# Up projection of the conv FFN: low-order weight products deferred by one step and interleaved with the next step's high-order products, across call boundaries

A Trainium2 kernel in Tile, reviewed for correctness before it was run.

## The reference

~~~python
import jax, jax.numpy as jnp
from jax import lax
import numpy as np
D_MODEL = 2048
BATCH = 1
SEQ = 256
DEPTH = 1
GRID_W = 64
CTX_LEN = 256
HEAD_DIM = 128
N_Q_HEADS = 16
N_KV_HEADS = 4
Q_PER_KV = N_Q_HEADS // N_KV_HEADS
WINDOW = 128
BLOCK = 128
ROPE_THETA = 10000.0
GLA_HEADS = 4
GLA_DK = D_MODEL // 2 // GLA_HEADS
GLA_DV = D_MODEL // GLA_HEADS
GLA_LOWRANK = 16
GLA_GATE_NORM = 16.0
GLA_CHUNK = 64
D_FF = 5632
CONV_W = 3
EPS = 1e-6
ATTN_WIDTH = N_Q_HEADS * HEAD_DIM
KV_WIDTH = N_KV_HEADS * HEAD_DIM
GLA_K_WIDTH = GLA_HEADS * GLA_DK
GLA_V_WIDTH = GLA_HEADS * GLA_DV
IN_SPLITS = (ATTN_WIDTH, KV_WIDTH, KV_WIDTH, GLA_K_WIDTH, GLA_K_WIDTH, GLA_V_WIDTH, GLA_V_WIDTH,
             GLA_LOWRANK, GLA_LOWRANK, D_MODEL, D_MODEL)
IN_WIDTH = sum(IN_SPLITS)
kernel_name = "hybrid_swa_gla_convffn_prefix_dit"
def rms_norm(x, g):
    xf = x.astype(jnp.float32)
    y = xf * lax.rsqrt(jnp.mean(xf * xf, axis=-1, keepdims=True) + EPS)
    return (y * g.astype(jnp.float32)).astype(x.dtype)
def modulate(x, g, shift, scale):
    return rms_norm(x, g) * (1 + scale) + shift
def split_heads(a, n_heads):
    return a.reshape(*a.shape[:-1], n_heads, -1)
def axial_rope_angles(n):
    rows = n // GRID_W
    row = jnp.repeat(jnp.arange(rows), GRID_W)
    col = jnp.tile(jnp.arange(GRID_W), rows)
    n_freq = HEAD_DIM // 4
    inv = ROPE_THETA ** (-jnp.arange(n_freq, dtype=jnp.float32) / n_freq)
    ang = jnp.concatenate([row[:, None] * inv, col[:, None] * inv], axis=-1)
    return jnp.cos(ang), jnp.sin(ang)
def apply_rope(x, cos, sin):
    half = HEAD_DIM // 2
    x1, x2 = x[..., :half].astype(jnp.float32), x[..., half:].astype(jnp.float32)
    c, s = cos[None, :, None, :], sin[None, :, None, :]
    return jnp.concatenate([x1 * c - x2 * s, x2 * c + x1 * s], axis=-1).astype(x.dtype)
def gqa_scores(q5, k):
    return jnp.einsum("bqhgd,bkhd->bhgqk", q5, k).astype(jnp.float32) * (HEAD_DIM ** -0.5)
def attend_with_sink(parts, sink_g):
    sink_b = sink_g[None, :, :, None]
    m = sink_b
    for s, _ in parts:
        m = jnp.maximum(m, s.max(axis=-1))
    denom = jnp.exp(sink_b - m)
    out = None
    for s, val in parts:
        p = jnp.exp(s - m[..., None])
        denom = denom + p.sum(axis=-1)
        o = jnp.einsum("bhgqk,bkhd->bqhgd", p, val.astype(jnp.float32))
        out = o if out is None else out + o
    return out / jnp.transpose(denom, (0, 3, 1, 2))[..., None]
def windowed_attention(q, k, v, k_ctx, v_ctx, sink):
    B, n = q.shape[:2]
    nb = n // BLOCK
    span = BLOCK + 2 * WINDOW
    pad = ((0, 0), (WINDOW, WINDOW), (0, 0), (0, 0))
    kp, vp = jnp.pad(k, pad), jnp.pad(v, pad)
    qb = jnp.swapaxes(q.reshape(B, nb, BLOCK, N_KV_HEADS, Q_PER_KV, HEAD_DIM), 0, 1)
    sink_g = sink.reshape(N_KV_HEADS, Q_PER_KV).astype(jnp.float32)
    s_ctx_all = None
    def block(args):
        qi, i = args
        start = i * BLOCK
        kw = lax.dynamic_slice_in_dim(kp, start, span, axis=1)
        vw = lax.dynamic_slice_in_dim(vp, start, span, axis=1)
        qpos = start + jnp.arange(BLOCK)
        kpos = start - WINDOW + jnp.arange(span)
        valid = ((jnp.abs(qpos[:, None] - kpos[None, :]) <= WINDOW)
                 & (kpos >= 0)[None, :] & (kpos < n)[None, :])
        s_lat = jnp.where(valid, gqa_scores(qi, kw), -jnp.inf)
        s_ctx = gqa_scores(qi, k_ctx)
        return attend_with_sink([(s_lat, vw), (s_ctx, v_ctx)], sink_g)
    o = lax.map(block, (qb, jnp.arange(nb)))
    return jnp.swapaxes(o, 0, 1).reshape(B, n, ATTN_WIDTH).astype(q.dtype)
def context_attention(q, k, v, sink):
    B, L = q.shape[:2]
    q5 = q.reshape(B, L, N_KV_HEADS, Q_PER_KV, HEAD_DIM)
    sink_g = sink.reshape(N_KV_HEADS, Q_PER_KV).astype(jnp.float32)
    o = attend_with_sink([(gqa_scores(q5, k), v)], sink_g)
    return o.reshape(B, L, ATTN_WIDTH).astype(q.dtype)
def gla_chunked(q, k, v, g, s0):
    B, T, H, _ = q.shape
    dv = v.shape[-1]
    nc = T // GLA_CHUNK
    def to_chunks(a):
        return jnp.transpose(a.reshape(B, nc, GLA_CHUNK, H, a.shape[-1]), (1, 0, 3, 2, 4)).astype(jnp.float32)
    causal = jnp.tril(jnp.ones((GLA_CHUNK, GLA_CHUNK), dtype=bool))[..., None]
    def step(S, inp):
        qc, kc, vc, gc = inp
        b = jnp.cumsum(gc, axis=2)
        b_last = b[:, :, -1:]
        o_inter = jnp.einsum("bhcd,bhde->bhce", qc * jnp.exp(b), S)
        rel = jnp.where(causal, b[:, :, :, None, :] - b[:, :, None, :, :], -jnp.inf)
        A = jnp.einsum("bhtd,bhsd,bhtsd->bhts", qc, kc, jnp.exp(rel))
        o = o_inter + jnp.einsum("bhts,bhse->bhte", A, vc)
        S = (jnp.exp(b_last[:, :, 0])[..., None] * S
             + jnp.einsum("bhsd,bhse->bhde", kc * jnp.exp(b_last - b), vc))
        return S, o
    S, o = lax.scan(step, s0, (to_chunks(q), to_chunks(k), to_chunks(v), to_chunks(g)))
    o = jnp.transpose(o, (1, 0, 3, 2, 4)).reshape(B, T, H, dv)
    return o.astype(v.dtype), S
def gla_final_state(k, v, g):
    b = jnp.cumsum(g.astype(jnp.float32), axis=1)
    w = jnp.exp(b[:, -1:] - b)
    return jnp.einsum("bthd,bthe->bhde", k.astype(jnp.float32) * w, v.astype(jnp.float32))
def flip(a):
    return a[:, ::-1]
def context_gla(q, k, v, gf, gb, need_out):
    if need_out:
        s0 = jnp.zeros((q.shape[0], GLA_HEADS, GLA_DK, GLA_DV), jnp.float32)
        of, sf = gla_chunked(q, k, v, gf, s0)
        ob, sb = gla_chunked(flip(q), flip(k), flip(v), flip(gb), s0)
        return sf, sb, of + flip(ob)
    return gla_final_state(k, v, gf), gla_final_state(flip(k), flip(v), flip(gb)), None
def latent_gla(q, k, v, gf, gb, sf, sb):
    of, _ = gla_chunked(q, k, v, gf, sf)
    ob, _ = gla_chunked(flip(q), flip(k), flip(v), flip(gb), sb)
    return of + flip(ob)
def project_heads(h, w_in, q_norm, k_norm, w_gate_f, b_gate_f, w_gate_b, b_gate_b):
    offs = np.cumsum(IN_SPLITS)[:-1].tolist()
    qa, ka, va, qb, kb, vb, rb, lrf, lrb, gate_a, gate_b = jnp.split(h @ w_in, offs, axis=-1)
    qa = rms_norm(split_heads(qa, N_Q_HEADS), q_norm)
    ka = rms_norm(split_heads(ka, N_KV_HEADS), k_norm)
    va = split_heads(va, N_KV_HEADS)
    qb = split_heads(qb, GLA_HEADS) * (GLA_DK ** -0.5)
    kb = split_heads(kb, GLA_HEADS)
    vb = split_heads(vb, GLA_HEADS)
    gf = split_heads(jax.nn.log_sigmoid((lrf @ w_gate_f + b_gate_f).astype(jnp.float32)) / GLA_GATE_NORM, GLA_HEADS)
    gb = split_heads(jax.nn.log_sigmoid((lrb @ w_gate_b + b_gate_b).astype(jnp.float32)) / GLA_GATE_NORM, GLA_HEADS)
    return qa, ka, va, qb, kb, vb, rb, gf, gb, gate_a, gate_b
def merge_branches(o_attn, o_gla, rb, gate_a, gate_b, gla_norm, w_attn_o, w_gla_o, w_out):
    B, T = o_attn.shape[:2]
    y_att = o_attn @ w_attn_o
    y_gla = (rms_norm(o_gla, gla_norm).reshape(B, T, GLA_V_WIDTH) * jax.nn.silu(rb)) @ w_gla_o
    return (jax.nn.sigmoid(gate_a) * y_att + jax.nn.sigmoid(gate_b) * y_gla) @ w_out
def conv_ffn(h, w_up, conv_w, conv_b, w_down):
    T = h.shape[1]
    u = h @ w_up
    up = jnp.pad(u, ((0, 0), (CONV_W // 2, CONV_W // 2), (0, 0)))
    u = sum(up[:, j:j + T] * conv_w[j] for j in range(CONV_W)) + conv_b
    a, g = jnp.split(u, 2, axis=-1)
    return (jax.nn.silu(a) * g) @ w_down
def setup_inputs(seed: int = 0) -> dict:
    key = jax.random.key(seed)
    ks = jax.random.split(key, 24)
    D, L = D_MODEL, DEPTH
    def nrm(k, shape, s):
        return jax.random.normal(k, shape, jnp.float32) * s
    return {
        "x": nrm(ks[0], (BATCH, SEQ, D), 1.0),
        "c": nrm(ks[1], (BATCH, D), 1.0),
        "ctx": nrm(ks[2], (BATCH, CTX_LEN, D), 1.0),
        "c_ctx": nrm(ks[3], (D,), 1.0),
        "w_mod": nrm(ks[4], (L, D, 6 * D), 0.5 * D ** -0.5),
        "b_mod": nrm(ks[5], (L, 6 * D), 0.02),
        "g_mix": 1.0 + nrm(ks[6], (L, D), 0.05),
        "w_in": nrm(ks[7], (L, D, IN_WIDTH), D ** -0.5),
        "q_norm": 1.0 + nrm(ks[8], (L, HEAD_DIM), 0.05),
        "k_norm": 1.0 + nrm(ks[9], (L, HEAD_DIM), 0.05),
        "attn_sink": nrm(ks[10], (L, N_Q_HEADS), 0.5),
        "w_gate_f": nrm(ks[11], (L, GLA_LOWRANK, GLA_K_WIDTH), GLA_LOWRANK ** -0.5),
        "b_gate_f": nrm(ks[12], (L, GLA_K_WIDTH), 0.1),
        "w_gate_b": nrm(ks[13], (L, GLA_LOWRANK, GLA_K_WIDTH), GLA_LOWRANK ** -0.5),
        "b_gate_b": nrm(ks[14], (L, GLA_K_WIDTH), 0.1),
        "gla_norm": 1.0 + nrm(ks[15], (L, GLA_DV), 0.05),
        "w_attn_o": nrm(ks[16], (L, ATTN_WIDTH, D), ATTN_WIDTH ** -0.5),
        "w_gla_o": nrm(ks[17], (L, GLA_V_WIDTH, D), GLA_V_WIDTH ** -0.5),
        "w_out": nrm(ks[18], (L, D, D), D ** -0.5),
        "g_ffn": 1.0 + nrm(ks[19], (L, D), 0.05),
        "w_up": nrm(ks[20], (L, D, 2 * D_FF), D ** -0.5),
        "conv_w": nrm(ks[21], (L, CONV_W, 2 * D_FF), CONV_W ** -0.5),
        "conv_b": nrm(ks[22], (L, 2 * D_FF), 0.02),
        "w_down": nrm(ks[23], (L, D_FF, D), D_FF ** -0.5),
    }
def reference(x, c, ctx, c_ctx, w_mod, b_mod, g_mix, w_in, q_norm, k_norm, attn_sink,
              w_gate_f, b_gate_f, w_gate_b, b_gate_b, gla_norm, w_attn_o, w_gla_o, w_out,
              g_ffn, w_up, conv_w, conv_b, w_down):
    n = x.shape[1]
    cos, sin = axial_rope_angles(n)
    for l in range(DEPTH):
        last = l == DEPTH - 1
        mod_x = jnp.split((jax.nn.silu(c) @ w_mod[l] + b_mod[l])[:, None, :], 6, axis=-1)
        mod_c = jnp.split((jax.nn.silu(c_ctx) @ w_mod[l] + b_mod[l])[None, None, :], 6, axis=-1)
        proj = lambda h: project_heads(h, w_in[l], q_norm[l], k_norm[l],
                                       w_gate_f[l], b_gate_f[l], w_gate_b[l], b_gate_b[l])
        qa, ka, va, qb, kb, vb, rb, gf, gb, gate_a, gate_b = proj(modulate(x, g_mix[l], mod_x[0], mod_x[1]))
        qa, ka = apply_rope(qa, cos, sin), apply_rope(ka, cos, sin)
        cqa, cka, cva, cqb, ckb, cvb, crb, cgf, cgb, cgate_a, cgate_b = proj(
            modulate(ctx, g_mix[l], mod_c[0], mod_c[1]))
        o_attn = windowed_attention(qa, ka, va, cka, cva, attn_sink[l])
        sf, sb, o_gla_c = context_gla(cqb, ckb, cvb, cgf, cgb, need_out=not last)
        o_gla = latent_gla(qb, kb, vb, gf, gb, sf, sb)
        x = x + mod_x[2] * merge_branches(o_attn, o_gla, rb, gate_a, gate_b, gla_norm[l],
                                          w_attn_o[l], w_gla_o[l], w_out[l])
        x = x + mod_x[5] * conv_ffn(modulate(x, g_ffn[l], mod_x[3], mod_x[4]),
                                    w_up[l], conv_w[l], conv_b[l], w_down[l])
        if not last:
            o_attn_c = context_attention(cqa, cka, cva, attn_sink[l])
            ctx = ctx + mod_c[2] * merge_branches(o_attn_c, o_gla_c, crb, cgate_a, cgate_b, gla_norm[l],
                                                  w_attn_o[l], w_gla_o[l], w_out[l])
            ctx = ctx + mod_c[5] * conv_ffn(modulate(ctx, g_ffn[l], mod_c[3], mod_c[4]),
                                            w_up[l], conv_w[l], conv_b[l], w_down[l])
    return x
_drawn_inputs = setup_inputs
def setup_inputs(seed=0):
    import zlib
    import numpy as np
    out = dict(_drawn_inputs(seed))
    spreads = {}
    factors = {'b_mod': 2.771,
     'g_mix': 4.929,
     'q_norm': 8.0,
     'k_norm': 8.0,
     'attn_sink': 8.0,
     'w_gate_f': 3.885,
     'b_gate_f': 8.0,
     'w_gate_b': 4.315,
     'b_gate_b': 8.0,
     'gla_norm': 8.0,
     'g_ffn': 3.663,
     'conv_b': 8.0}
    for name, (base, spread) in spreads.items():
        noise = np.random.default_rng([zlib.crc32(name.encode()), seed]).standard_normal(out[name].shape)
        drawn = base * np.exp(spread * noise) if base else spread * noise
        out[name] = __import__('jax').numpy.asarray(drawn.astype(out[name].dtype))
    for name, factor in factors.items():
        out[name] = (out[name] * factor).astype(out[name].dtype)
    return out
~~~

## The kernel before

This version passed the check below.

Parts that the change does not touch are left out, as marked.

~~~python
from contextlib import ExitStack
import numpy as np
import concourse.bass as bass
import concourse.tile as tile
from concourse import mybir
F32 = mybir.dt.float32
F32R = mybir.dt.float32r
U8 = mybir.dt.uint8
AF = mybir.ActivationFunctionType
ALU = mybir.AluOpType
AX = mybir.AxisListType
PSUM = bass.MemoryType.PSUM
P = 128
D = 2048
T = 256
KT = D // P
HD = 128
GRID_W = 64
EPS = 1e-6
NEG = -3.0e38
ORDERED = (mybir.EngineType.PE, mybir.EngineType.DVE, mybir.EngineType.Activation)
QA, KA, VA, QB, KB, VB, RB = 0, 2048, 2560, 3072, 4096, 5120, 7168
LR, GA, GB = 9216, 9248, 11296
LEAD = 4
NCOL = 128 + 4 * 88 + 16
WARM = (1, 8, 4, 3, 8)
MODB = [(t, 1) for t in range(4)] + [(t, 2) for t in range(4, 16, 2)]
DFF = 5632
SCALE = HD ** -0.5
# ... lines 30 to 37 left out
def layer_kernel(ctx, tc, A, out):
    nc = tc.nc
    V, S, G, PE = nc.vector, nc.scalar, nc.gpsimd, nc.tensor
    pool = lambda *a, **k: ctx.enter_context(tc.tile_pool(*a, **k))
# ... lines 42 to 53 left out
    def M(name, shape, dt=F32):
        return big.tile(shape, dt, name=name, tag="M")
    def W2(tag, name, shape, dt=F32):
        return f2.tile(shape, dt, name=name, tag=tag, bufs=F2_BUFS[tag])
    def bank(name, shape=(P, 512), side=False):
        return ps.tile(list(shape), F32, name=name, tag="side" if side else "main", bufs=3 if side else 1)
    def split(hi, lo, src):
        S.activation(hi, src, AF.Copy)
        V.tensor_tensor(lo, src, hi.bitcast(F32), op=ALU.subtract)
    last, pin = [None], [None]
    def mm(*a, **k):
        last[0] = PE.matmul(*a, **k).ins
    def after(i):
        if pin[0] is not None:
            tc.add_manual_dep(i.ins, pin[0].name, mybir.DependencyInfo(
                mybir.DependencyClass.NoSync, mybir.DependencyReason.DATA), reason="place among the products")
        return i
    V = Placed(V, after)
    S = Placed(S, after)
# ... lines 73 to 78 left out
    def in_order(start):
        before = {}
        for i in nc.cur_bb.bb.instructions[start:]:
            if i.engine in ORDERED:
                if i.engine in before:
                    tc.add_manual_dep(i, before[i.engine].name, mybir.DependencyInfo(
# ... lines 85 to 87 left out
    def load(dst, src):
        d = nc.sync.dma_start(dst, src).ins
        for g in gate:
            tc.add_manual_dep(d, g.name, mybir.DependencyInfo(
# ... lines 92 to 94 left out
        elif chain:
            tc.add_manual_dep(d, chain[-1].name, mybir.DependencyInfo(
# ... lines 97 to 100 left out
    cT = sm.tile([P, KT, 2], F32, name="cT", tag="t128", bufs=2)
    nc.scalar.dma_start(cT, A["k_cT"])
    sel = cst.tile([P, 34], F32, name="sel")
    nc.scalar.dma_start(sel, A["k_sel"])
    cols = cst.tile([P, NCOL], F32, name="cols")
    nc.scalar.dma_start(cols[:, 0:112], A["k_cols"][:, 0:112])
    ident = cst.tile([P, P], F32, name="ident")
    lmask = cst.tile([P, 7, P], U8, name="lmask")
    sink = cst.tile([P, 16], F32, name="sink")
    ones = cst.tile([P, P], F32, name="ones")
    cS = W2("fb", "cS", [P, KT, 32])
    ccol = cst.tile([P, KT], F32, name="ccol")
# ... lines 113 to 115 left out
    bsc1 = cst.tile([P, KT], F32, name="bsc1")
# ... lines 117 to 123 left out
    def flush():
        while later:
            later.pop(0)[1]()
    def tick():
        pin[0] = last[0]
# ... lines 129 to 135 left out
        if beside:
            beside[2] += beside[1]
            while beside[2] >= 1.0:
                beside[2] -= 1.0
                next(beside[0], None)
        pace()
        pin[0] = None
    def pace():
        bg_rate[1] += bg_rate[0]
        while bg_rate[1] >= 1.0 and bg_steps:
            bg_rate[1] -= 1.0
            bg_steps.pop(0)()
    opening = [True]
    def wload(src):
        n = src.shape[0] // P
        raw = wr.tile([P, 2, 512], F32, name="raw", tag="raw")
        load(raw[:, 0:n, :], src.rearrange("(c p) d -> p c d", p=P))
        return raw
    def wsplit(src, raw=None):
        raw = raw or wload(src)
        with tc.high_priority():
            hi = wh.tile([P, 2, 512], F32R, name="whi", tag="whi")
            lo = wh.tile([P, 2, 512], F32R, name="wlo", tag="wlo")
            n = src.shape[0] // P
            split(hi[:, 0:n, :], lo[:, 0:n, :], raw[:, 0:n, :])
        return hi, lo
    def proj_nat(w, r0, c0, kts, lhs, evac, get=wsplit, spare=0, banks=None):
        go = banks is None
        if go:
            banks = [bank("acm") if spare < 0 and i == 0 else bank("acx", side=True) if i < spare else
                     acc.tile([P, 512], F32, name="acc", tag="acc") for i in range(len(lhs))]
        for k0 in kts[::2]:
            tick()
            nk = min(2, kts[-1] + 1 - k0)
            hi, lo = get(w[r0 + k0 * P:r0 + (k0 + nk) * P, c0:c0 + 512])
            for i, l in enumerate(lhs):
                for k in range(nk):
                    kt = k0 + k
                    ahi, alo = l(kt)
                    mm(banks[i], ahi, hi[:, k, :], start=(go and kt == kts[0]), stop=False)
                    mm(banks[i], alo, hi[:, k, :], start=False, stop=False)
            if opening[0]:
                pace()
            for i, l in enumerate(lhs):
                for k in range(nk):
                    kt = k0 + k
                    mm(banks[i], l(kt)[0], lo[:, k, :], start=False, stop=(evac is not None and kt == kts[-1]))
        if evac is None:
            return banks
        for i in range(len(lhs)):
            evac(i, banks[i])
    def proj_T(w, c0, kts, rhs, evac, get=wsplit, banks=None, spare=(), fs=range(4)):
        n = len(rhs)
        per = 2 // n
        go = banks is None
        if go:
            banks = [bank("acx", side=True) if i in spare else acc.tile([P, 512], F32, name="acc", tag="acc")
                     for i in range(len(fs) // per)]
        for k0 in kts[::2]:
            tick()
            nk = min(2, kts[-1] + 1 - k0)
            hi, lo = get(w[k0 * P:(k0 + nk) * P, c0:c0 + 512])
            for part in range(2):
                if part and opening[0]:
                    pace()
                for f in fs:
                    for k in range(nk):
                        kt = k0 + k
                        w_ = (lo if part else hi)[:, k, f * P:(f + 1) * P]
                        for i, r in enumerate(rhs):
                            b = (f % per) if n == 1 else i
                            o = banks[f // per][:, b * T:(b + 1) * T]
                            ahi, alo = r(kt)
                            mm(o, w_, ahi, start=(go and kt == kts[0] and b == 0 and part == 0),
                                      stop=(evac is not None and kt == kts[-1] and part == 1), skip_group_check=True)
                            if part == 0:
                                mm(o, w_, alo, start=False, stop=False, skip_group_check=True)
        if evac is None:
            return banks
        for i in range(len(banks)):
            evac(i, banks[i])
    def proj_pair(w, c0, kts, pair, banks, evac):
        for k0 in kts[::2]:
            tick()
            nk = min(2, kts[-1] + 1 - k0)
            hi, lo = wsplit(w[k0 * P:(k0 + nk) * P, c0:c0 + 512])
            for f in range(4):
                for k in range(nk):
                    mm(banks[f], hi[:, k, f * P:(f + 1) * P], pair(k0 + k),
                              start=(k0 + k == kts[0]), stop=False, skip_group_check=True)
            for f in range(4):
                for k in range(nk):
                    mm(banks[f][:, 0:T], lo[:, k, f * P:(f + 1) * P], pair(k0 + k)[:, 0, :],
                              start=False, stop=(k0 + k == kts[-1]), skip_group_check=True)
        for f in range(4):
            evac(f, banks[f])
    ALL = list(range(KT))
    def mod_both(b):
        t0, n = MODB[b]
        w = 2 * n * P
        nk = 2048 // w
        src = A[f"k_wm{b}"]
        raws, a, tr = [], [], []
        def get(i):
            raw = M("mraw", [P, nk, w])
            load(raw, src[i].rearrange("p (k w) -> p k w", k=nk))
            raws.append(raw)
        def step(i):
            if i == 0:
                a.append(bank(f"pm{b}", (P, w), side=True))
            for k in range(nk):
                kt = i * nk + k
                q = 32 * (kt % 4)
                PE.matmul(a[0][q:q + 32, :], cS[:, kt, :], raws[i][:, k, :], start=(kt < 4), stop=(kt >= 12))
            if i == 16 // nk - 1:
                copy()
        def copy():
            tr.append(W2("fb", "mtr", [P, w]))
            S.activation(tr[0], a[0], AF.Copy)
        def fold():
            pc = bank(f"pcol{b}", (P, 2, n, 2))
            for part in range(2):
                for j in range(n):
                    PE.matmul(pc[:, part, j, :], tr[0][:, (part * n + j) * P:(part * n + j + 1) * P], sel[:, 0:2],
                              start=True, stop=True)
            for part, dst, add in ((0, shift1, bmod), (1, scale1, bsc1)):
                V.tensor_tensor(dst[:, :, t0:t0 + n], pc[:, part].rearrange("p n s -> p s n"),
                                add[:, t0:t0 + n].unsqueeze(1).to_broadcast([P, 2, n]), op=ALU.add)
            d = scale1[:, :, t0:t0 + n]
            V.tensor_tensor(d, d, gmix[:, t0:t0 + n].unsqueeze(1).to_broadcast([P, 2, n]), op=ALU.mult)
        n_ = 16 // nk
        return [lambda i=i: get(i) for i in range(n_)], [lambda i=i: step(i) for i in range(n_)] + [fold]
    pcl_side = [True]
    def matvec(parts, put=lambda fn: defer(3, fn)):
        seq = [(part, j, k0) for part in parts for j in range(part[4]) for k0 in range(0, KT, 2)]
        raws, a = {}, []
        def get(i):
            if i < len(seq) and i not in raws:
                (w, c0, _, _, _, _), j, k0 = seq[i]
                raws[i] = wload(w[k0 * P:k0 * P + 256, c0 + j * 512:c0 + (j + 1) * 512])
        def step(i):
            (_, _, vec, dst, _, b0), j, k0 = seq[i]
            get(i)
            get(i + 1)
            if k0 == 0:
                a[:] = [W2("mod", "macc", [P, 512])]
            raw = raws[i]
            for k in range(2):
                kt = k0 + k
                if kt == 0:
                    V.tensor_scalar(a[0], raw[:, 0, :], vec[:, 0:1], None, op0=ALU.mult)
                else:
                    V.scalar_tensor_tensor(a[0], raw[:, k, :], vec[:, kt:kt + 1], a[0],
                                           op0=ALU.mult, op1=ALU.add)
            if k0 == KT - 2:
                tr = W2("mod", "mtr", [P, 16, 32])
                V.transpose(tr.rearrange("p a c -> p (a c)"), a[0])
                rs = sm.tile([P, 16], F32, name="mrs", tag="mrs", bufs=2)
                V.tensor_reduce(rs, tr, op=ALU.add, axis=AX.X)
                def out():
                    pc = bank("pcl", (32, 16), side=pcl_side[0])
                    mm_b(pc, sel[:, 0:32], rs, start=True, stop=True)
                    pv = pc.rearrange("p (a b) -> p b a", b=4)
                    d = dst[:, 4 * j:4 * j + 4]
                    for b4 in range(4):
                        V.tensor_copy(d[32 * b4:32 * b4 + 32, :], pv[:, b4, :])
                    if b0 is not None:
                        V.tensor_tensor(d, d, bmod[:, b0 + j * 4:b0 + j * 4 + 4], op=ALU.add)
                put(out)
        return [lambda i=i: step(i) for i in range(len(seq))]
    def rows_from_cols(name, col):
        pt = bank("pt_" + name, (KT, P), side=True)
        turn_b(pt, col, ident)
        row = sm.tile([KT, P], F32, name="row", tag="t128", bufs=2)
        S.activation(row, pt, AF.Copy)
        d = dram.tile([KT, P], F32, name="d" + name)
# ... lines 312 to 315 left out
    shift1 = cst.tile([P, 2, KT], F32, name="shift1")
    scale1 = cst.tile([P, 2, KT], F32, name="scale1")
    shift2 = cst.tile([P, KT], F32, name="shift2")
    scale2 = cst.tile([P, KT], F32, name="scale2")
    gcol1 = cst.tile([P, KT], F32, name="gcol1")
    gcol2 = cst.tile([P, KT], F32, name="gcol2")
    s2w = cst.tile([P, 4], F32, name="s2w")
    def rms_scale(ss, n, shape):
        v = sm.tile(shape, F32, name="msq", tag="msq")
        r = sm.tile(shape, F32, name="rstd", tag="rstd")
        t = sm.tile(shape, F32, name="newt", tag="newt")
# ... lines 327 to 334 left out
    def token_rows(tag, name, cols):
        pr = bank("pr", (P, T), side=True)
        for t in range(2):
            dg = sm.tile([P, P], F32, name="dg", tag="t128", bufs=2)
# ... lines 339 to 350 left out
    def token_sum(s, q, to):
        x_ = xr[2 * s + q // 2][:, 4 * (q % 2):4 * (q % 2) + 4, :]
        sq = wr.tile([P, 4, T], F32, name="sq4", tag="raw")
        S.activation(sq, x_, AF.Square)
        V.tensor_tensor(sq[:, 0:2, :], sq[:, 0:2, :], sq[:, 2:4, :], op=ALU.add)
        for k in range(2):
            PE.matmul(to[:, s, :], ones[:, 0:P], sq[:, k, :], start=(s == 0 and q == 0 and k == 0),
                      stop=(q == 3 and k == 1), skip_group_check=True)
        warm(WARM[0])
    cold = []
    def warm(n):
        if not cold:
            cold.append(acc.tile([P, 512], F32, name="warm", tag="acc"))
        for _ in range(n):
            PE.matmul(cold[0][:, 0:P], ones[:, 0:P], ones[:, 0:P], start=True, stop=True)
    def token_factors(ps_):
        vt = wr.tile([P, 2, 2 * T], F32, name="vt", tag="raw")
# ... lines 368 to 376 left out
        V.tensor_tensor(rf, rf, t, op=ALU.mult)
        rrow1.extend(r[:, s, :] for s in range(2))
    def h_tok(s, t):
        return lambda kt: (hh[s][kt // 8][:, kt % 8, t * P:(t + 1) * P],
# ... lines 381 to 384 left out
    h_xc = h_x + [h_tok(1, 0), h_tok(1, 1)]
    def affine_split(hi, lo, xk, row, scale, shift):
        V.scalar_tensor_tensor(xk, xk, scale, row, op0=ALU.mult, op1=ALU.mult)
        S.activation(hi, xk, AF.Identity, bias=shift)
        V.scalar_tensor_tensor(lo, xk, shift, hi.bitcast(F32), op0=ALU.add, op1=ALU.subtract)
    def affine_hi(ss, t0, n):
        los = []
        for s in ss:
            for kt in range(t0, t0 + n):
                if kt % 8 == 0:
                    hh[s].append(M(f"h{s}{kt // 8}hi", [P, 8, T], F32R))
                    hl[s].append(M(f"h{s}{kt // 8}lo", [P, 8, T], F32R))
                xk = xr[2 * s + kt // 8][:, kt % 8, :]
                hi, lo = hh[s][kt // 8][:, kt % 8, :], hl[s][kt // 8][:, kt % 8, :]
                sh = shift1[:, s, kt:kt + 1]
                V.scalar_tensor_tensor(xk, xk, scale1[:, s, kt:kt + 1], rrow1[s], op0=ALU.mult, op1=ALU.mult)
                S.activation(hi, xk, AF.Identity, bias=sh)
                los.append((lo, xk, sh, hi))
        return los
    def affine_lo(los):
        for lo, xk, sh, hi in los:
            end = V.scalar_tensor_tensor(lo, xk, sh, hi.bitcast(F32), op0=ALU.add, op1=ALU.subtract)
        return end.ins
    def affine_group(ss, t0, n):
        return affine_lo(affine_hi(ss, t0, n))
    def add_to(dst, first):
        def evac(i, b):
            if first:
                S.activation(dst(i), b, AF.Copy)
            else:
                V.tensor_tensor(dst(i), dst(i), b, op=ALU.add)
        return evac
    hh, hl = [[], []], [[], []]
    mods = [mod_both(b) for b in range(len(MODB))]
    of_group = [[b for b, (t, _) in enumerate(MODB) if t0 <= t < t0 + n] for t0, n in groups]
    def prep(g):
# ... lines 421 to 431 left out
        for o in out:
            todo.append(lambda o=o, f=(rest.pop(0) if o[0] and rest else None): ((f and f()), o[1]()))
        return todo
    qb0 = [W2("fc", "qb0", [P, 512]) for _ in range(4)]
# ... lines 436 to 439 left out
    for gi, (t0, n) in enumerate(groups):
        run = ["Q", "K", "V"] if n == 1 else ["Q0", "Q1", "K", "V"]
        runs.append(run[::-1] if gi % 2 else run)
        if n == 1:
            chunks.extend([(t0, 0), (t0, 1)][::-1 if gi % 2 else 1])
        else:
            chunks.extend([w_in[t0 * P:t0 * P + 256, C0[b]:C0[b] + 512] for b in runs[-1]])
    loaded, ready = [], []
    def fetch(n=1):
        for _ in range(n):
            if not chunks:
                return
            src = chunks.pop(0)
            if isinstance(src, tuple):
                kt, p = src
                raw = wr.tile([P, 2, 512], F32, name="raw", tag="raw")
# ... lines 456 to 465 left out
    def halve_hi():
        if loaded:
            raw = loaded.pop(0)
            hi = wh.tile([P, 2, 512], F32R, name="whi", tag="whi")
            lo = wh.tile([P, 2, 512], F32R, name="wlo", tag="wlo")
            S.activation(hi, raw, AF.Copy)
            half.append((raw, hi, lo))
    def halve_lo():
        if half:
            raw, hi, lo = half.pop(0)
            V.tensor_tensor(lo, raw, hi.bitcast(F32), op=ALU.subtract)
            ready.append((hi, lo))
    def halve():
        halve_hi()
        halve_lo()
    def take(_=None):
        fetch()
        halve()
        return ready.pop(0)
    def take_one():
        pair = []
        def kv(i):
            def get(_):
                if not pair:
                    pair.append(ready.pop(0))
                return tuple(x[:, i:i + 1, :] for x in pair[0])
            return get
        return {"Q": lambda _: tuple(x.rearrange("p (o a) b -> p o (a b)", o=1) for x in ready.pop(0)),
                "K": kv(0), "V": kv(1)}
    opened = here()
# ... lines 496 to 500 left out
    ec = sm.tile([P, KT, 2], F32, name="ec", tag="t128", bufs=2)
# ... lines 502 to 543 left out
    for gi, (t0, n) in enumerate(groups):
        kts = ALL[t0:t0 + n]
        run = runs[gi]
        more = gi + 1 < len(groups)
# ... lines 548 to 557 left out
        if n == 1:
            t, n_ = groups[gi + 1]
            pm, fold = mods[gi + 1][1][:-1], mods[gi + 1][1][-1]
            los = []
            first_ = lambda t=t, n_=n_, los=los: los.extend(affine_hi((0, 1), t, n_))
            last_ = lambda los=los: affine_lo(los)
            idle = lambda: None
            wait = (2, 1, 1, 0)[gi]
            bg_steps.extend([idle] * wait + pm + [lambda: (fold(), halve_hi(), first_()), lambda: (last_(), halve_lo())])
            bg_steps.append(halve)
            bg_rate[:] = [1.0, 0.0]
        elif more:
            bg_steps.extend(prep(gi + 1))
            bg_rate[:] = [1.5 * len(bg_steps) / (2 * len(run)) + 0.01, 0.0]
        one = take_one()
        for b in run:
            keep = more and (b == "V" if gi % 2 == 0 else b[0] == "Q")
            banks = held.pop(b, None)
            if b == "Q0" and "Q" in held:
                q4 = held.pop("Q")
                banks, held["Q1"] = q4[0:2], q4[2:4]
            evac = None if keep else add_to(outs[b], b[0] not in done)
            get = one[b] if n == 1 else take
            if b == "V":
                r = proj_nat(w_in, 0, VB, kts, h_xc, evac, get, 2, banks)
            elif b == "K":
                r = proj_T(w_in, KB, kts, [h_all(0), h_all(1)], evac, get, banks)
            elif b == "Q":
                r = proj_T(w_in, QB, kts, [h_all(0)], evac, get, banks, (2, 3), (4, 5, 6, 7, 0, 1, 2, 3))
            else:
                r = proj_T(w_in, C0[b], kts, [h_all(0)], evac, get, banks, (0, 1) if b == "Q1" else ())
            if keep:
                held[b] = r
            elif b != "Q0" or "Q1" not in run[run.index(b):]:
                done.add(b[0])
        while bg_steps:
            bg_steps.pop(0)()
    V.tensor_scalar(nbg, nbg, -1.0, None, op0=ALU.mult)
    in_order(opened)
    opening[0] = False
    chain.clear()
    wtm = M("wtm", [P, 1024])
# ... lines 600 to 610 left out
    for k4 in range(4):
        for s in range(2):
            for part in (hh, hl):
                for k in range(4):
                    kt = 4 * k4 + k
                    PE.matmul(pl[32 * k:32 * k + 32, s * T:(s + 1) * T], wlr[:, kt, :],
                              part[s][kt // 8][:, kt % 8, :].bitcast(F32),
                              start=(k4 == 0 and s == 0 and part is hh),
                              stop=(k4 == 3 and part is hl), skip_group_check=True)
    lrp = W2("fb", "lrp", [P, 512])
    S.activation(lrp, pl, AF.Copy)
# ... lines 622 to 631 left out
    ssg = sm.tile([P, 4, 2], F32, name="ssg", bufs=1)
# ... lines 633 to 638 left out
    def gla_A(h, kb, qb, res):
# ... lines 640 to 642 left out
        R = M("segs", [P, 4, 2, T])
        PF, SB, SX, PX = (R[:, i] for i in range(4))
# ... lines 645 to 663 left out
        at = sm.tile([P, 2, P], F32, name="at", tag="at", bufs=1)
# ... lines 665 to 722 left out
        tot = sm.tile([P, 2], F32, name="tot", tag="tot", bufs=2)
# ... lines 724 to 744 left out
        split(atc[0], atc[1], pa)
        res.extend((ats, atc))
    def gla_o(h, a, vh, vl):
        ats, atc = a
# ... lines 749 to 778 left out
    mods = [(w_mod, part * D, ccol, dst, 4, part * 16) for part, dst in
            ((2, gcol1), (3, shift2), (4, scale2), (5, gcol2))]
    bg_steps.extend(matvec(mods[:3], put_sum))
    bg_rate[:] = [0.3, 0.0]
    qbt = M("qb", [P, 8, T])
# ... lines 784 to 821 left out
    def norm_rope(b, r, t, tag):
# ... lines 823 to 826 left out
        s4 = sm.tile([P, 4], F32, name="s4", tag="s4")
# ... lines 828 to 841 left out
    def ka_evac(i, b):
# ... lines 843 to 848 left out
        defer(2 + i, turn)
    pcl_side[0] = False
    bg_rate[0] = 1.0
    proj_nat(w_in, 0, KA, ALL, h_xc, ka_evac)
    vah, val = v_block(VA, "va", 2)
    oh, ol = [], []
    def qa_block(g):
        qT = M("qT", [P, 2, 4, T], F32R)
        def evac(t, b):
            z = norm_rope(b, rq, t, "fc")
            def turn():
# ... lines 860 to 863 left out
            defer(2 + t, turn)
        proj_nat(w_in, 0, QA + g * 512, ALL, h_x, evac)
        return qT
    def attend(g, qT):
# ... lines 868 to 870 left out
        for t in range(2):
            mx = sm.tile([P, 4], F32, name="mx", tag="mx")
            es = sm.tile([P, 4], F32, name="es", tag="es")
            ds_ = sm.tile([P, 4], F32, name="ds", tag="ds")
            sc = []
            for h in range(4):
                qh, ql = (qT[:, i, h, t * P:(t + 1) * P] for i in range(2))
                pS = bank("pS", side=True)
                mm_b(pS, qh, kTh[:, g, :], start=True, stop=False)
                mm_b(pS, qh, kTl[:, g, :], start=False, stop=False)
                mm_b(pS, ql, kTh[:, g, :], start=False, stop=True)
                s_ = W2("fa", "s", [P, 512])
                V.tensor_tensor_reduce(out=s_, in0=pS, in1=amask[:, t, :], scale=1.0, scalar=NEG,
# ... lines 884 to 900 left out
            for k in range(4):
# ... lines 902 to 908 left out
                vk_h, vk_l = vah[:, k, g * P:(g + 1) * P], val[:, k, g * P:(g + 1) * P]
                mm_b(po, vk_h, th, start=(k == 0), stop=False)
                mm_b(po, vk_h, tl, start=False, stop=False)
                mm_b(po, vk_l, th, start=False, stop=(k == 3))
                if k in (1, 3):
                    yield
# ... lines 915 to 933 left out
    gl = [M(f"gl{i}", [P, 8, T], F32R) for i in range(2)]
    def to_T(src, hi, lo, j, t):
        pt = bank("pto", (P, 4, P), side=True)
        for k in range(4):
            turn_b(pt[:, k, :], src[:, k * P:(k + 1) * P], ident)
        q4 = slice((j % 2) * 4, (j % 2) * 4 + 4)
        split(hi[j // 2][:, q4, t * P:(t + 1) * P], lo[j // 2][:, q4, t * P:(t + 1) * P], pt)
    for j in range(4):
        def rb_evac(t, b, j=j):
# ... lines 943 to 948 left out
        proj_nat(w_in, 0, RB + j * 512, ALL, h_x, rb_evac)
    def tok(hi, lo, t):
        return lambda kt: (hi[kt // 8][:, kt % 8, t * P:(t + 1) * P],
                           lo[kt // 8][:, kt % 8, t * P:(t + 1) * P])
    sig = []
    mh = [M(f"mh{i}", [P, 8, T], F32R) for i in range(2)]
# ... lines 955 to 983 left out
    ss1 = sm.tile([P, 2, 4], F32, name="ss1", bufs=1)
    defer(4, lambda: V.scalar_tensor_tensor(scale2, scale2, 1.0, gffn, op0=ALU.add, op1=ALU.mult))
    bg_steps.extend(matvec([(w_up, 0, shift2, s2w, 1, None)], put_sum))
    bg_rate[:] = [0.4, 0.0]
    h2u, h2, rrow2 = [], [], []
    for j in range(4):
        def wo_evac(t, b, j=j):
# ... lines 991 to 995 left out
            def turn():
                pt = bank("ptx1", (P, 4, P), side=True)
                for k in range(4):
                    turn_b(pt[:, k, :], x1[t][:, j * 512 + k * P:j * 512 + (k + 1) * P], ident)
                dst = x1T[j // 2][:, (j % 2) * 4:(j % 2) * 4 + 4, t * P:(t + 1) * P]
                S.activation(dst, pt, AF.Copy)
                if t:
                    h2u.append(M(f"h2u{j}", [P, 4, 2, T], F32R))
                    for k in range(4):
                        kt = 4 * j + k
                        xk = x1T[kt // 8][:, kt % 8, :]
                        hi, lo = h2u[j][:, k, 0, :], h2u[j][:, k, 1, :]
                        S.activation(hi, xk, AF.Copy, scale=scale2[:, kt:kt + 1])
                        V.scalar_tensor_tensor(lo, xk, scale2[:, kt:kt + 1], hi.bitcast(F32),
                                               op0=ALU.mult, op1=ALU.subtract)
            defer(1 + t, turn)
        proj_nat(A["w_out"][0], 0, j * 512, ALL, [tok(mh, ml, 0), tok(mh, ml, 1)], wo_evac)
    def second_norm():
        s1 = sm.tile([P, 2], F32, name="s1", bufs=1)
        V.tensor_reduce(s1, ss1, op=ALU.add, axis=AX.X)
        r1 = rms_scale(s1, D, [P, 2])
        def rows():
            pr = bank("pr", (P, T), side=True)
            for t in range(2):
                dg = sm.tile([P, P], F32, name="dg", tag="t128", bufs=2)
                V.tensor_scalar(dg, ident, r1[:, t:t + 1], None, op0=ALU.mult)
                mm_b(pr[:, t * P:(t + 1) * P], ones[:, 0:P], dg, start=True, stop=True)
            rrow2.append(W2("fb", "rrow", [P, T]))
            S.activation(rrow2[0], pr, AF.Copy)
            h2.extend(M(f"h2{i}", [P, 4, 2, T], F32R) for i in range(4))
            for kt in range(KT):
                xk = x1T[kt // 8][:, kt % 8, :]
                affine_split(h2[kt // 4][:, kt % 4, 0, :], h2[kt // 4][:, kt % 4, 1, :], xk, rrow2[0],
                             scale2[:, kt:kt + 1], shift2[:, kt:kt + 1])
        defer(0, rows)
    defer(2, second_norm)
    up_stage.append(1)
    bg_rate[0] = 0.0
    def up_banks(side):
        if side:
            while sums and count[0] - sums[0][0] >= 4:
                defer(3, sums.pop(0)[1])
        two = [acc.tile([P, 512], F32, name="acc", tag="acc") for _ in range(2)]
        return two + [bank("accs", side=side or f) for f in range(2)]
    for half, blocks in enumerate((range(0, 6), range(6, 11))):
        n = len(blocks)
        ah, al = [], []
        for i, j in enumerate(blocks):
            if i % 2 == 0:
                ah.append(M("ah", [P, 8, T], F32R))
                al.append(M("al", [P, 8, T], F32R))
            if j == 1:
                bg_steps.extend(matvec(mods[3:], put_sum))
                bg_rate[:] = [0.45, 0.0]
            u = [[W2("fc", "u", [P, 2, T]) for _ in range(2)] for _ in range(2)]
            def up_evac(f, b, side, j=j, u=u, i=i, ah=ah, al=al):
                p_ = f // 2
                uu = u[side][p_]
                d = uu[:, f % 2, :]
                fi = side * 44 + j * 4 + f
                us = W2("fa", "us", [P, T])
                S.activation(us, b[:, T:2 * T], AF.Copy)
                V.tensor_tensor(us, b[:, 0:T], us, op=ALU.add)
                if j == 0 and side == 0:
                    V.tensor_tensor(us, us, rrow2[0], op=ALU.mult)
                    S.activation(us, us, AF.Identity, bias=s2w[:, f:f + 1])
                S.activation(d, us, AF.Identity, scale=cw1[:, fi:fi + 1], bias=cb[:, fi:fi + 1])
                V.scalar_tensor_tensor(d[:, 1:T], us[:, 0:T - 1], cw0[:, fi:fi + 1], d[:, 1:T],
                                       op0=ALU.mult, op1=ALU.add)
                V.scalar_tensor_tensor(d[:, 0:T - 1], us[:, 1:T], cw2[:, fi:fi + 1], d[:, 0:T - 1],
                                       op0=ALU.mult, op1=ALU.add)
                if f % 2 == 0:
                    return
                if side == 0:
                    S.activation(uu, uu, AF.Silu)
                else:
                    V.tensor_tensor(uu, uu, u[0][p_], op=ALU.mult)
                    q = slice((i % 2) * 4 + 2 * p_, (i % 2) * 4 + 2 * p_ + 2)
                    split(ah[i // 2][:, q, :], al[i // 2][:, q, :], uu)
            for side in range(2):
                hin = h2u if j == 0 and side == 0 else h2
                proj_pair(w_up, side * DFF + j * 512, ALL, lambda kt, hin=hin: hin[kt // 4][:, kt % 4, :, :],
                          up_banks(side), lambda f, b, side=side: up_evac(f, b, side))
        if half == 0:
            assert not bg_steps
            while sums:
                sums.pop(0)[1]()
            flush()
            gate2 = rows_from_cols("gate2", gcol2)
        for j in range(4):
            def dn_evac(t, b, j=j, half=half, gate2=gate2):
                js = slice(j * 512, (j + 1) * 512)
                y = W2("fc", "yd", [P, 512])
                V.tensor_tensor(y, b, gate2[:, js], op=ALU.mult)
                if half == 0:
                    V.tensor_tensor(x1[t][:, js], x1[t][:, js], y, op=ALU.add)
                else:
                    V.tensor_tensor(y, x1[t][:, js], y, op=ALU.add)
                    nc.sync.dma_start(out[0, t * P:(t + 1) * P, js], y)
            proj_nat(w_down, blocks[0] * 512, j * 512, list(range(n * 4)), [tok(ah, al, 0), tok(ah, al, 1)],
                     dn_evac)
def _consts():
    p = np.arange(P)
    ident = np.eye(P, dtype=np.float32)
    sel = np.zeros((P, 34), np.float32)
    sel[p, p % 32] = 1.0
    sel[:, 32] = p % 32 < 16
    sel[:, 33] = p % 32 >= 16
    lmask = np.zeros((P, 7, P), np.uint8)
    for lv in range(7):
        lmask[:, lv, :] = ((p[:, None] >> lv) ^ (p[None, :] >> lv)) == 1
    amask = np.zeros((P, 2, 512), np.float32)
    amask[:, 0, P:2 * P] = np.where(p[None, :] <= p[:, None], 0.0, NEG)
    amask[:, 1, 0:P] = np.where(p[None, :] >= p[:, None], 0.0, NEG)
    t = np.arange(T)
    n_freq = HD // 4
    inv = (np.float32(10000.0) ** (-np.arange(n_freq, dtype=np.float32) / np.float32(n_freq))).astype(np.float32)
    row = (t // GRID_W).astype(np.float32)
    col = (t % GRID_W).astype(np.float32)
    ang = np.concatenate([row[:, None] * inv, col[:, None] * inv], axis=1).astype(np.float32)
    c, s = np.cos(ang), np.sin(ang)
    tab = np.stack([np.concatenate([c, c], 1), np.concatenate([-s, s], 1)], axis=1).astype(np.float32)
    rope = np.ascontiguousarray(tab.reshape(2, P, 2, P).transpose(1, 0, 2, 3))
    return {"k_ident": ident, "k_sel": sel, "k_lmask": lmask,
            "k_amask": amask, "k_rope": rope}
def _layouts(i):
    f = lambda n: np.asarray(i[n], dtype=np.float32)
    col = lambda v: v.reshape(-1, P).T
    tokens = lambda v: v.T.reshape(2, 8, P, T).transpose(0, 2, 1, 3)
    out = {"k_xT": tokens(f("x")[0]), "k_cxT": tokens(f("ctx")[0]),
           "k_cT": np.stack([col(f("c")[0]), col(f("c_ctx"))], axis=2),
           "k_cols": np.concatenate([col(f(n)[0]) for n in ("b_mod", "g_mix", "g_ffn")]
                                    + [col(f("conv_w")[0, j]) for j in range(3)]
                                    + [col(f(n)[0]) for n in ("conv_b", "b_gate_f", "b_gate_b")], axis=1),
           "k_wlr": f("w_in")[0][:, LR:LR + 32].reshape(KT, P, 32).transpose(1, 0, 2)}
    wm = f("w_mod")[0][:, 0:2 * D].reshape(KT, P, 2, D)
    for b, (t0, n) in enumerate(MODB):
        w = 2 * n * P
        nk = 2048 // w
        blk = wm[:, :, :, t0 * P:(t0 + n) * P].reshape(KT // nk, nk, P, w)
        out[f"k_wm{b}"] = blk.transpose(0, 2, 1, 3).reshape(KT // nk, P, 2048)
    return out
_INS = ["x", "w_mod", "w_in", "q_norm", "k_norm", "attn_sink",
        "w_gate_f", "w_gate_b", "gla_norm", "w_attn_o", "w_gla_o", "w_out",
        "w_up", "w_down"]
def kernel(**inputs):
    import concourse.bacc as bacc
    from concourse.bass_utils import run_bass_kernel_spmd
    nc = bacc.Bacc("TRN2", target_bir_lowering=False, num_devices=1,
                   dynamic_dma_scratch_size=4096)
    arrays, aps = {}, {}
    data = {n: inputs[n] for n in _INS}
    data.update(_consts())
    data.update(_layouts(inputs))
    for name, v in data.items():
        a = np.ascontiguousarray(v)
        arrays[f"in_{name}"] = a
        aps[name] = nc.dram_tensor(f"in_{name}", a.shape, mybir.dt.from_np(a.dtype), kind="ExternalInput").ap()
    out = nc.dram_tensor("out_0", (1, T, D), F32, kind="ExternalOutput").ap()
    with tile.TileContext(nc) as tc:
        with ExitStack() as ctx:
            layer_kernel(ctx, tc, aps, out)
    r = run_bass_kernel_spmd(nc, [arrays], core_ids=[0])
    return r.results[0]["out_0"]
~~~

## The change

In `proj_pair` each pair of weight tiles needs high products (`hi` against both activation halves) and low products (`lo` against the high half). The change holds the eight low products of a step in a list `low` and issues one after each high product of the next step, so the tensor engine does not wait for the `lo` half of the split. The list outlives the call, so a block's last low products and its evacuations run inside the first step of the following block. A `drain()` after the block loop finishes the remainder before the down projection.

~~~diff
--- before.py
+++ after.py
@@ -213,23 +213,33 @@
         if evac is None:
             return banks
         for i in range(len(banks)):
             evac(i, banks[i])
+    low = []
+    def drain():
+        while low:
+            low.pop(0)()
     def proj_pair(w, c0, kts, pair, banks, evac):
+        def low_product(f, k, lo, xk, end):
+            mm(banks[f][:, 0:T], lo[:, k, f * P:(f + 1) * P], xk[:, 0, :], start=False, stop=end,
+               skip_group_check=True)
+            if end:
+                evac(f, banks[f])
         for k0 in kts[::2]:
             tick()
             nk = min(2, kts[-1] + 1 - k0)
             hi, lo = wsplit(w[k0 * P:(k0 + nk) * P, c0:c0 + 512])
+            mine = []
             for f in range(4):
                 for k in range(nk):
-                    mm(banks[f], hi[:, k, f * P:(f + 1) * P], pair(k0 + k),
-                              start=(k0 + k == kts[0]), stop=False, skip_group_check=True)
-            for f in range(4):
-                for k in range(nk):
-                    mm(banks[f][:, 0:T], lo[:, k, f * P:(f + 1) * P], pair(k0 + k)[:, 0, :],
-                              start=False, stop=(k0 + k == kts[-1]), skip_group_check=True)
-        for f in range(4):
-            evac(f, banks[f])
+                    xk = pair(k0 + k)
+                    mm(banks[f], hi[:, k, f * P:(f + 1) * P], xk,
+                       start=(k0 + k == kts[0]), stop=False, skip_group_check=True)
+                    mine.append(lambda a=(f, k, lo, xk, k0 + k == kts[-1]): low_product(*a))
+                    if low:
+                        low.pop(0)()
+            drain()
+            low.extend(mine)
     ALL = list(range(KT))
     def mod_both(b):
         t0, n = MODB[b]
         w = 2 * n * P
@@ -1075,8 +1085,9 @@
             for side in range(2):
                 hin = h2u if j == 0 and side == 0 else h2
                 proj_pair(w_up, side * DFF + j * 512, ALL, lambda kt, hin=hin: hin[kt // 4][:, kt % 4, :, :],
                           up_banks(side), lambda f, b, side=side: up_evac(f, b, side))
+        drain()
         if half == 0:
             assert not bg_steps
             while sums:
                 sums.pop(0)[1]()
~~~

## The check

The check is the build for the chip, then a run in the instruction-level simulator with its race detector on. The run must end, and the outputs must be finite and agree with the reference within bounds. The ways it can end:

A. it passes
B. a data race: two accesses to the same memory (SBUF, PSUM or DRAM) that nothing orders, a PSUM bank conflict among them
C. a semaphore race: a wait that different increments can meet, or an increment or clear that is not ordered with a wait and can change what the wait sees
D. deadlock or hang: instructions wait on each other for ever, whether the build finds the cycle, the simulator stops, or the run times out
E. NaN or inf turns up in an output or on the way
F. wrong values: finite, but they differ from the reference by more than the check allows
G. a read of memory that was never written or still holds another tile's data, or an access out of bounds
H. the build refuses the kernel: no space, an operand or instruction that the hardware rules do not allow, or a check of the builder such as low-precision accumulation
I. the chip stops the program with an error

## The review, before the run

**Matmul order and flags.** A step has 4 f × 2 k = 8 high products, and `low` holds 8 entries, so the two pair one to one. `drain()` then finds nothing left. In each bank the first write is still the high product with `start` set. The product with `end` (kt 15) comes last, after every high product of that bank. Safe.

**Bound arguments of the deferred products.** `lambda a=(f, k, lo, xk, ...)` freezes its values. `low_product` closes over its own call's `banks` and `evac`. Safe at this level.

**PSUM.** Side 0 takes two `acc`, one `main` and one `side` bank. Side 1 takes two `acc` and two `side`. With the overlap, four `acc`, one `main` and three `side` are live. `main` has 1 buffer and `side` 3, which leaves four banks of the eight for `acc`. The fit is exact. The `pcl` bank on `main` is deferred three ticks into a side 1 call, after step 0 has drained the older `main` bank. Each new `start` clears a different bank from the one still accumulating. Safe.

**Weight slots.** A `wlo` tile lives one step longer. Its release needs only the high products of the next step to proceed, so no cycle is visible. The last `h2u` reads move into step 0 of the next call, before `ah` and `al` are first written.

**Evacuation callbacks: the least trusted place.** The call passes `lambda f, b, side=side: up_evac(f, b, side)`. Only `side` is bound. `up_evac` is a variable of `layer_kernel`, looked up when the lambda runs, and each trip over `j` rebinds it with fresh defaults `j=j, u=u, i=i`. This was harmless while `proj_pair` evacuated before returning. Now the evacuations run in the next call:

- Side 0 of block j runs inside side 1 of the same j. `up_evac` is still j's. Correct.
- Side 1 of block j runs inside side 0 of block j+1. By then `u` has been replaced and `def up_evac` has run again, so the callback carries j+1, the new `u` and i+1.
- The last block of each half is drained before any rebinding. Correct.

Tracing j=0, side 1, evacuated in step 0 of (j=1, side 0):

- f=0 and f=1 use `fi = 44 + 4 + f` instead of `44 + f`, so the conv taps and bias are wrong. They write block 1's `u[1][0]`.
- At f=1, `V.tensor_tensor(uu, uu, u[0][p_], op=ALU.mult)` reads block 1's `u[0][0]`. That tile is first written when side 0 of block 1 is evacuated, which is in the next call. It is a read before any write.
- The `fc` slots served earlier tiles (`qb0`, `yd`-sized work, older `u`), so the bytes are unwritten for this tile or belong to another one.

A second consequence follows. `split(ah[i // 2][:, q, :], ...)` uses i=1, so `q` is 4:6 and 6:8. Indices 0:4 of `ah[0]` and `al[0]` are never written in either half. The `w_down` projection reads them as kt 0..3. Block n-1's range is written twice, by block n-2 and by its own evacuation.

Even if the reads were tolerated, the numbers would be wrong. Tile's dependencies cannot repair this, because the code itself names the wrong tile. The tool may report it at build, since a tile has no slot before its first write, or in the simulator as a refused read. The underlying fault is the same.

**Rest.** `rrow2`, `s2w` and `h2` are filled by ticks well before their use. Tick counts and `bg_steps` are unchanged, so `assert not bg_steps` still holds. dtypes and shapes are unchanged.

Chances: A 2%, B 1%, C 1%, D 9%, E 4%, F 6%, G 70%, H 6%, I 1%.

Forecast: G.

## The result

The version read memory that it had not written, or went out of bounds.

~~~text
RuntimeError: Attempt to read data for sbuf tensor u_11400 (id: 1647) accessed memory that's potentially conflicting with
  - yo_10906 (line 57, 
~~~

## The repair

A later version passed the same check. Against the failing version:

~~~diff
--- before.py
+++ after.py
@@ -1051,21 +1051,23 @@
         n = len(blocks)
         ah, al = [], []
         for i, j in enumerate(blocks):
             if i % 2 == 0:
                 ah.append(M("ah", [P, 8, T], F32R))
                 al.append(M("al", [P, 8, T], F32R))
             if j == 1:
                 bg_steps.extend(matvec(mods[3:], put_sum))
                 bg_rate[:] = [0.45, 0.0]
-            u = [[W2("fc", "u", [P, 2, T]) for _ in range(2)] for _ in range(2)]
+            u = []
             def up_evac(f, b, side, j=j, u=u, i=i, ah=ah, al=al):
                 p_ = f // 2
+                if f == 0:
+                    u.append([W2("fc", "u", [P, 2, T]) for _ in range(2)])
                 uu = u[side][p_]
                 d = uu[:, f % 2, :]
                 fi = side * 44 + j * 4 + f
                 us = W2("fa", "us", [P, T])
                 S.activation(us, b[:, T:2 * T], AF.Copy)
                 V.tensor_tensor(us, b[:, 0:T], us, op=ALU.add)
                 if j == 0 and side == 0:
                     V.tensor_tensor(us, us, rrow2[0], op=ALU.mult)
                     S.activation(us, us, AF.Identity, bias=s2w[:, f:f + 1])
@@ -1079,19 +1081,19 @@
                 if side == 0:
                     S.activation(uu, uu, AF.Silu)
                 else:
                     V.tensor_tensor(uu, uu, u[0][p_], op=ALU.mult)
                     q = slice((i % 2) * 4 + 2 * p_, (i % 2) * 4 + 2 * p_ + 2)
                     split(ah[i // 2][:, q, :], al[i // 2][:, q, :], uu)
             for side in range(2):
                 hin = h2u if j == 0 and side == 0 else h2
                 proj_pair(w_up, side * DFF + j * 512, ALL, lambda kt, hin=hin: hin[kt // 4][:, kt % 4, :, :],
-                          up_banks(side), lambda f, b, side=side: up_evac(f, b, side))
+                          up_banks(side), lambda f, b, e=up_evac, side=side: e(f, b, side))
         drain()
         if half == 0:
             assert not bg_steps
             while sums:
                 sums.pop(0)[1]()
             flush()
             gate2 = rows_from_cols("gate2", gcol2)
         for j in range(4):
             def dn_evac(t, b, j=j, half=half, gate2=gate2):
~~~

## Which parts matter

Each of these was run through the same check:

- only the part of the repair at lines 1060 to 1063 (from `u = [[W2("fc", "u", [P, 2, T]) for _ in range(2)] for _ in range(2)]`) of the failing version: was refused by the build ("IndexError: list index out of range /   line 237, in <lambda>: mine.append(lambda a=(f, k, lo, xk, k0 + k == kts[-1]): low_product(*a)) /   line 226, in low_product: evac(f, banks[f])")
- only the part of the repair at lines 1088 to 1088 (from `up_banks(side), lambda f, b, side=side: up_evac(f, b, side))`) of the failing version: passed the check

## Why

**The fault.** The change moves evacuations out of the call that requested them. In the failing version `proj_pair` ends each step with `low.extend(mine)`. The eight low products of a call's last step, including those that call `evac(f, banks[f])`, therefore run during the first step of the next call, or in the `drain()` after the block loop for the last block of a half. The callback handed over is `lambda f, b, side=side: up_evac(f, b, side)`. It freezes `side` but looks up `up_evac` only when it runs, and each trip over `j` rebinds that name by `def up_evac(f, b, side, j=j, u=u, i=i, ah=ah, al=al)`. Before the change every evacuation ran before the call returned, so the late lookup was harmless.

**Order of events.** Side 0 of block 0 is evacuated inside side 1 of block 0, while `up_evac` is still block 0's. Side 1 of block 0 is evacuated inside side 0 of block 1. By then `u` is a new list and `up_evac` carries block 1's `j`, `u` and `i`.

- At f=0 and f=1 the callback uses `fi` = 44 + 4 + f instead of 44 + f, and it writes block 1's `u[1][0]`.
- At f=1, `V.tensor_tensor(uu, uu, u[0][p_], op=ALU.mult)` reads block 1's `u[0][0]`. Nothing has written that tile yet, because block 1's side 0 is evacuated only in the call after this one.

The tool names a tile `u` whose bytes conflict with an older tile, `yo_10906`. That fits this read. The line that allocates `yo` is left out, so its sharing of the `fc` tag is inferred.

By the code, the same shift also leaves indices 0:4 of `ah[0]` and `al[0]` unwritten in each half. The check stopped before it could show this.

**The repair.** The cure is `e=up_evac` as a default in the callback. It is evaluated when `proj_pair` is called, so each evacuation keeps its own block's `j`, `u` and `i`. This part alone passed the check, which also compares outputs with the reference, so it cures the fault and does not merely silence the checker.

The other part replaces the four eager `u` tiles by `u = []` and appends a pair when `f == 0`. Alone it does not help: the build refused it with `IndexError: list index out of range`, raised through `evac(f, banks[f])`. The rebinding explains that error. Block 0's side 1 callback reaches block 1's empty `u`, appends one pair, and then evaluates `u[side][p_]` with `side` equal to 1 in a list of length 1. This is direct support for the late lookup.

That part is therefore not needed for correctness under this check. It moves the `tile()` calls to the time of use. Whether it helps slot use or speed is not shown.

**Not settled.** The message is cut off. It does not say which element of `u` is `u_11400`, which instruction read it, or which trip it came from.

## On a chip

The fault would do harm on a chip. By the code, the instructions themselves name the wrong tile, conv taps and destination, so the multiply would take whatever bytes lie in that slot, and the down projection would read parts of `ah[0]` and `al[0]` that were never written. This rests on the code; no chip run is shown.

## The review in hindsight

The forecast of G was right, and the deciding step was to ask which names the deferred callback still looks up when it runs. The review noted "Only `side` is bound", listed which evacuations cross a rebinding of `up_evac`, and worked block 0's side 1 through to the read of block 1's `u[0][0]`. The part runs confirm that cause: binding `up_evac` alone passes.

The review's list of earlier owners of the slot, "`qb0`, `yd`-sized work, older `u`", does not name `yo`, the tile that the tool reported. The phrase "`yd`-sized work" may cover it; the allocation of `yo` is in lines left out, so this cannot be checked.

The review left open whether the build or the simulator would report the read.

## What to carry to other kernels

When a change delays a callback past the call that received it, list every name the callback and its inner functions look up late, and find where a loop rebinds each one. Freezing some arguments in the outer lambda does not protect a function name that the loop defines again. The dependency tracking orders the tiles the code names, so it cannot repair a callback that names the next trip's tile; bind the function itself when the callback is made, and check that the names the function reads in its own body are not rebound either.
